# A change to a kernel

A Trainium2 kernel in Tile for eight cores. Each change is traced through the code before it is run; then its result is given, and at the end why.

## The inputs

From the reference program:

~~~python
D_MODEL = 1024
BATCH = 1
SEQ = 512
DEPTH = 1
SSM_HEADS = 16
SSM_HEAD_DIM = 64
SSM_D_INNER = SSM_HEADS * SSM_HEAD_DIM
SSM_GROUPS = 2
SSM_STATE = 128
SSM_CONV_DIM = SSM_D_INNER + 2 * SSM_GROUPS * SSM_STATE
GDN_HEADS = 8
GDN_HEAD_K = 128
GDN_HEAD_V = 128
GDN_K_DIM = GDN_HEADS * GDN_HEAD_K
GDN_V_DIM = GDN_HEADS * GDN_HEAD_V
GDN_QKV_DIM = 2 * GDN_K_DIM + GDN_V_DIM
CONV_K = 4
CHUNK = 64
FFN_HIDDEN = -(-8 * D_MODEL // (3 * 256)) * 256
EPS = 1e-6
IN_SPLIT_SIZES = (SSM_D_INNER, SSM_CONV_DIM, SSM_HEADS,
                  GDN_QKV_DIM, GDN_V_DIM, GDN_HEADS, GDN_HEADS,
                  D_MODEL, D_MODEL)
IN_DIM = sum(IN_SPLIT_SIZES)
IN_SPLIT_IDX = tuple(int(i) for i in np.cumsum(IN_SPLIT_SIZES)[:-1])
kernel_name = "hybrid_ssd_gdn_gated_merge_block"
_first_inputs = setup_float32
_narrow_inputs = setup_float32
~~~

The reference program's inputs, by name, type and shape, before any split over the cores:

~~~text
x: bfloat16 [1, 512, 1024]
norm_mix_w: bfloat16 [1, 1024]
w_in: bfloat16 [1, 1024, 8736]
ssm_conv_w: bfloat16 [1, 4, 1536]
ssm_conv_b: bfloat16 [1, 1536]
ssm_dt_bias: bfloat16 [1, 16]
ssm_a_log: bfloat16 [1, 16]
ssm_d: bfloat16 [1, 16]
ssm_norm_w: bfloat16 [1, 1024]
gdn_conv_w: bfloat16 [1, 4, 3072]
gdn_a_log: bfloat16 [1, 8]
gdn_dt_bias: bfloat16 [1, 8]
gdn_norm_w: bfloat16 [1, 128]
w_proj_ssm: bfloat16 [1, 1024, 1024]
w_proj_gdn: bfloat16 [1, 1024, 1024]
w_out: bfloat16 [1, 1024, 1024]
norm_ffn_w: bfloat16 [1, 1024]
w_ffn_in: bfloat16 [1, 1024, 5632]
w_ffn_down: bfloat16 [1, 2816, 1024]
final_norm_w: bfloat16 [1024]
~~~

## The kernel

This version passes the check below. Parts that the changes do not touch are left out, as marked.

~~~python
from concourse import mybir, bass
from concourse.alu_op_type import AluOpType as A
from concourse.replica_groups import PhysicalAddress, get_dma_mask_from_physical, logical_to_physical_core_id
F = mybir.ActivationFunctionType
BF = mybir.dt.bfloat16
F32 = mybir.dt.float32
SYNC = mybir.DependencyInfo(mybir.DependencyClass.Sync, mybir.DependencyReason.DATA)
NOSYNC = mybir.DependencyInfo(mybir.DependencyClass.NoSync, mybir.DependencyReason.SCHED_ONLY)
C_ZS, C_XS, C_B, C_C, C_DT = 0, 1024, 2048, 2304, 2560
C_Q, C_K, C_V = 2576, 3600, 4624
C_ZG, C_A, C_BETA = 5648, 6672, 6680
C_GS, C_GG = 6688, 7712
# ... lines 13 to 22 left out
def kernel(tc, ins, outs):
    nc = tc.nc
    V, S, PE, G = nc.vector, nc.scalar, nc.tensor, nc.gpsimd
# ... lines 26 to 28 left out
    def nosync(after, before):
        tc.add_manual_dep(after.ins, before.ins.name, NOSYNC, reason="act table phase")
    with tc.sbuf_pool(name="sb", bufs=1) as sb, tc.psum_pool(name="ps", bufs=1) as ps:
        _n = [0]
        def T(shape, dt=BF, name=None, tag=None, bufs=1):
            _n[0] += 1
            if tag:
                return sb.tile(shape, dt, name=name or f"t{_n[0]}", tag=tag, bufs=bufs)
            return sb.tile(shape, dt, name=name or f"t{_n[0]}")
        def TB(shape, dt=BF, name=None):
            return T(shape, dt, name, tag="two_k", bufs=24)
        def TT(shape=(128, 512), dt=BF):
            return T(list(shape), dt, tag="tmp", bufs=5)
        def P(tag, shape, dt=F32, bufs=2):
            _n[0] += 1
            return ps.tile(shape, dt, name=f"p{_n[0]}", tag=tag, bufs=bufs)
        gsR, ggR = T([128, 8, 64], name="gsR"), T([128, 8, 64], name="ggR")
# ... lines 46 to 51 left out
        with tc.collective(replica_groups=[list(range(8))], shared_outs=shared, sems=11) as cc:
            def a2a(dst, src, sem):
                inc = cc.remote_dma_broadcast_einops(dst[:], src[:], remote_sem=cc.sems[sem], rearrange="R p S f -> S p R f")
                cc.wait_inc(cc.sems[sem], inc, acquire=[dst[:]])
            def ag(dst, src, sem, pat):
                inc = cc.remote_dma_broadcast_einops(dst[:], src[:], remote_sem=cc.sems[sem], repeat=pat)
                cc.wait_inc(cc.sems[sem], inc, acquire=[dst[:]])
            ident = T([128, 128], name="ident")
            ones = T([128, 128], name="ones")
# ... lines 61 to 63 left out
            epsc = T([128, 2], F32, name="epsc")
# ... lines 65 to 68 left out
            xt = [TB([128, 1024], name=f"x{c}") for c in range(4)]
# ... lines 70 to 80 left out
            wab = T([128, 8, 4], name="wab")
# ... lines 82 to 86 left out
            alog = T([128, 3], name="alog")
# ... lines 88 to 94 left out
            srow = T([5, 3, 128], name="srow")
# ... lines 96 to 100 left out
            wload("B", grp * 128 + C_B)
            wload("C", grp * 128 + C_C)
            wload("zs", pid * 128 + C_ZS)
            wload("zg", pid * 128 + C_ZG)
            lrow = T([17, 128], name="lrow")
            nc.sync.dma_start(out=lrow[0:8], in_=ins["norm_ffn_w"][0].rearrange("(k p) -> k p", p=128))
            nc.sync.dma_start(out=lrow[8:16], in_=ins["ssm_norm_w"][0].rearrange("(k p) -> k p", p=128))
            nc.sync.dma_start(out=lrow[16:17], in_=ins["gdn_norm_w"][:, :])
            wload("gs", pid * 128 + C_GS)
            nc.sync.dma_start(out=dcol[0:64, :], in_=ins["ssm_d"][:, 0:1].to_broadcast([64, 1]))
            nc.sync.dma_start(out=dcol[64:128, :], in_=ins["ssm_d"][:, 1:2].to_broadcast([64, 1]))
            wload("gg", pid * 128 + C_GG)
            xo = TB([128, 1024], name="xo")
            nc.sync.dma_start(out=xo[0:64], in_=ins["x"][0, bass.ds(pid * 64, 64), :])
            fwb = T([128, 512], name="fwb")
            for h in range(2):
                nc.sync.dma_start(out=fwb[h * 64:(h + 1) * 64, :],
                                  in_=ins["final_norm_w"][h * 512:(h + 1) * 512].unsqueeze(0).to_broadcast([64, 512]))
            bulk = []
            def bload(**kw):
# ... lines 121 to 123 left out
                bulk.append(d)
                return d
            wps, wpg, wo = (T([128, 8, 1024], name=n) for n in ("wps", "wpg", "wo"))
            for t, key in ((wps, "w_proj_ssm"), (wpg, "w_proj_gdn"), (wo, "w_out")):
                src = ins[key][0].rearrange("(k p) c -> p k c", p=128)
                for k in range(8):
                    bload(out=t[:, k], in_=src[:, k])
# ... lines 131 to 136 left out
            G.affine_select(out=tri[:], in_=ones[:], pattern=[[1, 128]], compare_op=A.is_ge, fill=0.0,
                            base=0, channel_multiplier=-1)
            neg = T([128, 128], name="neg")
            V.memset(neg[:], 0.0)
            G.affine_select(out=neg[:], in_=neg[:], pattern=[[1, 128]], compare_op=A.is_ge, fill=-1e30,
                            base=0, channel_multiplier=-1)
            lmask = []
            for l in range(7):
                b = 1 << l
                m = T([128, 128], name=f"lm{l}")
                mv = m[:].rearrange("p (n h r) -> p n h r", h=2, r=b)
                V.memset(m[:], 0.0)
                V.memset(mv[:, :, 1, :], -1.0)
                nb = 128 // (2 * b)
                G.affine_select(out=m[:], in_=m[:], pattern=[[-2 * b, nb], [0, 2 * b]], compare_op=A.is_ge, fill=0.0,
                                base=0, channel_multiplier=1)
                G.affine_select(out=m[:], in_=m[:], pattern=[[2 * b, nb], [0, 2 * b]], compare_op=A.is_ge, fill=0.0,
                                base=b - 1, channel_multiplier=-1)
                lmask.append(m)
            Pb, M = [None], [None]
            for l in range(1, 7):
                MP = TB([128, 2, 4, 128], name=f"MP{l}")
                G.memset(MP[:, 1], 0.0)
                Pb.append(MP[:, 1])
                M.append(MP[:, 0])
            ub = [T([128, 515], name=f"u{i}") for i in range(2)]
# ... lines 163 to 371 stand in the diff
            V.tensor_tensor(Ut, M[0][:], b4(ident), op=A.add)
# ... lines 373 to 440 stand in the diff
                b = 1 << l
                for hf in range(2):
                    hs = slice(hf * 2, hf * 2 + 2)
                    pp = P(TAG[hf], [128, 2, 64])
                    for c in range(2):
# ... lines 446 to 452 stand in the diff
                    for c in range(2):
                        cg = hf * 2 + c
                        if l < 6:
                            rhs = Pb[l][:, cg].rearrange("p (n h r) -> p n h r", h=2, r=b)[:, :, 0, :]
                            PE.matmul(ptu[:, 0, c], lhsT=Ut[:, cg], rhs=rhs, start=True, stop=True)
                    for c in range(2):
                        cg = hf * 2 + c
                        rhs = Ut[:, cg].rearrange("p (n h r) -> p n h r", h=2, r=b)[:, :, 1, :]
                        PE.matmul(ptu[:, 1, c], lhsT=Pb[l][:, cg], rhs=rhs, start=True, stop=True)
                    if l < 6:
                        tv = ev(Tt[:, hs], b, 0)
# ... lines 464 to 490 stand in the diff
            Mh, Cg = [], []
            for h in range(2):
                m = T([128, 4, 128], name=f"Mh{h}")
# ... lines 494 to 513 stand in the diff
                    o = py[h * 64:(h + 1) * 64, c, :]
                    PE.matmul(o, lhsT=xdt[:, c, h, :], rhs=Mh[h][:, c, :], start=True, stop=(c == 0))
                    if c:
                        PE.matmul(o, lhsT=Sm[c][:, h, :], rhs=Cg[h][:, c * 128:(c + 1) * 128], start=False, stop=True)
# ... lines 518 to 575 stand in the diff
            def lact(*a, **kw):
                i = S.activation(*a, **kw)
                nosync(i, pl)
                return i
            lno = T([128, 512], F32, tag="f2k", bufs=2)
            lact(lno[:], pn[:], F.Ln, scale=1.0 / 128, bias=epsc[:, 1:2])
# ... lines 582 to 599 stand in the diff
            xoT = T([128, 8, 64], name="xoT")
            V.tensor_copy(xoT[:], pxo[:])
            sq = TT((128, 8, 64))
            V.tensor_tensor(sq[:], ysR[:], ysR[:], op=A.mult)
            psn = P("ms", [128, 2, 64])
            for g in range(2):
                for r in range(4):
                    PE.matmul(psn[:, g, :], lhsT=ones[:], rhs=sq[:, g * 4 + r, :], start=(r == 0), stop=(r == 3))
            lns = T([128, 2, 64], F32)
            i_ = S.activation(lns[:], psn[:], F.Ln, scale=1.0 / 512, bias=epsc[:, 0:1])
            nosync(i_, pl)
            rs = T([128, 2, 64])
            S.activation(rs[:], lns[:], F.Exp, scale=-0.5)
            ysw = TT((128, 8, 64))
            sn0 = 46
            V.tensor_tensor(ysw[:], ysR[:], cols[:, sn0:sn0 + 8].unsqueeze(2).to_broadcast([128, 8, 64]), op=A.mult)
            ysn = T([128, 2, 4, 64])
            V.tensor_tensor(ysn[:], ysw[:].rearrange("p (g r) f -> p g r f", g=2),
                            rs[:].unsqueeze(2).to_broadcast([128, 2, 4, 64]), op=A.mult)
            def tproj(wt, rhs, hf, tag):
                pm = P(tag, [128, 4, 64])
                for m in range(4):
                    for k in range(8):
                        mm = hf * 4 + m
                        PE.matmul(pm[:, m, :], lhsT=wt[:, k, mm * 128:(mm + 1) * 128], rhs=rhs(k), start=(k == 0), stop=(k == 7))
                return pm
            wd = [[None] * 8 for _ in range(3)]
            dsrc = ins["w_ffn_down"][0].rearrange("(r h) c -> h r c", h=352)
            def wdload(i, gate=None):
                t, r = i // 8, i % 8
                wd[t][r] = TB([128, 1024], name=f"wd{t}_{r}")
                d = bload(out=wd[t][r][0:HS[t]], in_=dsrc[t * 128:t * 128 + HS[t], r])
                if gate is not None:
# ... lines 633 to 635 left out
            m1, m2, mg = TT((128, 8, 64)), TT((128, 8, 64)), T([128, 8, 64], name="mg")
            for hf in range(2):
                hs = slice(hf * 4, hf * 4 + 4)
                pS_ = tproj(wps, lambda k: ysn[:, k // 4, k % 4, :], hf, "mm")
                V.tensor_tensor(m1[:, hs], pS_[:], gsR[:, hs], op=A.mult)
            for hf in range(2):
                hs = slice(hf * 4, hf * 4 + 4)
                pG_ = tproj(wpg, lambda k: ygR[:, k, :], hf, "mm")
                V.tensor_tensor(m2[:, hs], pG_[:], ggR[:, hs], op=A.mult)
                V.tensor_tensor(mg[:, hs], m1[:, hs], m2[:, hs], op=A.add)
            x2b = [T([128, 4, 64], name=f"x2b{i}") for i in range(2)]
            sq2 = TT((128, 8, 64))
            for hf in range(2):
                pm = P("cA" if hf == 0 else "cB", [128, 4, 64])
                for k0 in (0, 4):
                    for m in range(4):
                        mm = hf * 4 + m
                        for k in range(k0, k0 + 4):
                            PE.matmul(pm[:, m, :], lhsT=wo[:, k, mm * 128:(mm + 1) * 128], rhs=mg[:, k, :],
                                      start=(k == 0 and m == 0), stop=(k == 7), skip_group_check=True)
                V.tensor_tensor(x2b[hf][:], pm[:], xoT[:, hf * 4:hf * 4 + 4, :], op=A.add)
                V.tensor_tensor(sq2[:, hf * 4:hf * 4 + 4, :], x2b[hf][:], x2b[hf][:], op=A.mult)
                ag((x2A, x2B)[hf], x2b[hf], 4 + hf, "R p k f -> S p k R f")
            pr2 = P("ms", [128, 64])
# ... lines 660 to 674 left out
            for t in range(3):
                n = HS[t]
                pgu = []
                for gu in range(2):
                    pm = P("mm" if gu == 0 else "ms", [128, 512])
# ... lines 680 to 688 left out
                sg = TT()
# ... lines 690 to 699 left out
            for hf in range(2):
                o = pd[hf * 64:(hf + 1) * 64]
                for m in range(4):
                    PE.matmul(o[:, m * 128:(m + 1) * 128], lhsT=x2b[hf][:, m, :], rhs=ident[:], start=(m == 0), stop=False,
                              skip_group_check=True)
# ... lines 705 to 741 left out
~~~

## The check

Each version is built for the chip and then run in the instruction-level simulator with its race detector on. The run must end, and the outputs must be finite and agree with the reference within bounds. A version can fail by a data race, a semaphore race, a deadlock, NaN or inf, wrong values, a read of memory that it has not written, or a refusal by the build. The simulator fills memory that was never written with NaN and refuses most reads of bytes that still belong to an earlier tile. Tile gives a tile its slot at its first write; tiles of one tag take their slots in the order in which the code first writes them, while other ready work may be reordered; a deadlock over slots is found when the kernel is built.

## Change 1, to the kernel above

~~~diff
--- before.py
+++ after.py
@@ -163,209 +163,203 @@
             for t in ub:
                 V.memset(t[:, 0:3], 0.0)
             S.preload_act_table_set("natural_log_exp_and_others")
-            with tc.manual_schedule(engines={mybir.EngineType.PE, mybir.EngineType.DVE, mybir.EngineType.Activation}):
+            def nv(i):
+                return i.rearrange("p a b -> p (a b)")
+            ss = T([128, 5], F32, name="ss")
+            lnr, rst = T([128, 4], F32), T([128, 4], F32)
+            junkA, junkV = TB([128, 1024]), TB([128, 1024])
+            dr = [T([128, 128], name=f"dr{c}") for c in range(4)]
+            cols = T([128, 64], F32, name="cols")
+            hT = T([128, 8, 512], name="hT")
+            CW = {"q": 8, "k": 12, "v": 16, "xs": 20, "B": 26, "C": 32}
+            diag = {}
+            def mkdiag(nm, eng):
+                diag[nm] = T([128, 4, 128], name="dg_" + nm)
+                for j in range(4):
+                    cw = cols[:, CW[nm] + j:CW[nm] + j + 1]
+                    if eng is V:
+                        V.tensor_scalar(diag[nm][:, j, :], in0=ident[:], scalar1=cw, scalar2=None, op0=A.mult)
+                    else:
+                        G.tensor_scalar(diag[nm][:, j, :], in0=ident[:], scalar1=cw, scalar2=1.0, op0=A.mult, op1=A.mult)
+            def sqA(src, o):
+                S.activation(junkA[:, 0:src.shape[1]], src, F.Square, accum_out=o)
+            def sqV(src, o):
+                V.scalar_tensor_tensor(junkV[:, 0:src.shape[1]], in0=src, scalar=1.0, in1=src, op0=A.mult, op1=A.mult, accum_out=o)
+            def rscale(c):
+                S.activation(lnr[:, c:c + 1], ss[:, c:c + 1], F.Ln, scale=1.0 / 1024, bias=epsc[:, 0:1])
+                S.activation(rst[:, c:c + 1], lnr[:, c:c + 1], F.Exp, scale=-0.5)
+                V.tensor_scalar(dr[c][:], in0=ident[:], scalar1=rst[:, c:c + 1], scalar2=None, op0=A.mult)
+            def proj1(pm, nm, k):
+                PE.matmul(pm[:], lhsT=w[nm][:, k, :], rhs=hT[:, k, :], start=(k == 0), stop=(k == 7))
+            ENG = mybir.EngineType
+            with tc.manual_schedule(engines={ENG.PE, ENG.DVE, ENG.Activation}):
                 pwm = P("mm", [128, 512])
-                for i in range(10):
+                for i in range(12):
                     PE.matmul(pwm[:], lhsT=xt[0][:, 0:128], rhs=xt[0][:, 0:512], start=True, stop=True)
-                ss = T([128, 5], F32, name="ss")
-                lnr, rst = T([128, 4], F32), T([128, 4], F32)
-                junkA, junkV = TB([128, 1024]), TB([128, 1024])
-                def sqA(src, o):
-                    S.activation(junkA[:, 0:src.shape[1]], src, F.Square, accum_out=o)
-                def sqV(src, o):
-                    V.scalar_tensor_tensor(junkV[:, 0:src.shape[1]], in0=src, scalar=1.0, in1=src, op0=A.mult, op1=A.mult, accum_out=o)
-                dr = [T([128, 128], name=f"dr{c}") for c in range(4)]
-                def rscale(c):
-                    S.activation(lnr[:, c:c + 1], ss[:, c:c + 1], F.Ln, scale=1.0 / 1024, bias=epsc[:, 0:1])
-                    S.activation(rst[:, c:c + 1], lnr[:, c:c + 1], F.Exp, scale=-0.5)
-                    V.tensor_scalar(dr[c][:], in0=ident[:], scalar1=rst[:, c:c + 1], scalar2=None, op0=A.mult)
                 sqA(xt[0][:], ss[:, 0:1])
                 sqV(xt[1][:], ss[:, 1:2])
                 rscale(0)
                 sqA(xt[2][:], ss[:, 2:3])
                 rscale(1)
-                sqA(xt[3][:, 0:512], ss[:, 3:4])
-                sqV(xt[3][:, 512:1024], ss[:, 4:5])
+                sqV(xt[3][:, 0:512], ss[:, 3:4])
+                sqA(xt[3][:, 512:1024], ss[:, 4:5])
                 V.tensor_tensor(ss[:, 3:4], ss[:, 3:4], ss[:, 4:5], op=A.add)
                 rscale(2)
                 rscale(3)
                 pc = P("ms", [128, 64], BF)
-                cols = T([128, 64], F32, name="cols")
                 PE.transpose(pc[:, 0:8], nrow[:], ident[0:8, 0:8])
                 for b in range(3):
                     PE.transpose(pc[:, 8 + 4 * b:12 + 4 * b], grow[:, b, :], ident[0:4, 0:4])
                 V.tensor_copy(cols[:, 0:20], pc[:, 0:20])
-                CW = {"q": 8, "k": 12, "v": 16, "xs": 20, "B": 26, "C": 32}
-                diag = {}
-                def mkdiag(nm, eng):
-                    diag[nm] = T([128, 4, 128], name="dg_" + nm)
-                    for j in range(4):
-                        cw = cols[:, CW[nm] + j:CW[nm] + j + 1]
-                        if eng is V:
-                            V.tensor_scalar(diag[nm][:, j, :], in0=ident[:], scalar1=cw, scalar2=None, op0=A.mult)
-                        else:
-                            G.tensor_scalar(diag[nm][:, j, :], in0=ident[:], scalar1=cw, scalar2=1.0, op0=A.mult, op1=A.mult)
-                hT = T([128, 8, 512], name="hT")
                 pab = P("cA", [128, 4, 4])
+                pmk = P("mm", [128, 512])
+                def hproj(k):
+                    proj1(pmk, "k", k)
+                    for c in range(4):
+                        PE.matmul(pab[:, c, :], lhsT=hT[:, k, c * 128:(c + 1) * 128], rhs=wab[:, k, :],
+                                  start=(k == 0 and c == 0), stop=(k == 7), skip_group_check=True)
                 for k in range(8):
-                    pt = P("mm" if k % 2 else "ms", [128, 4, 128])
+                    pt = P("cB" if k % 2 else "ms", [128, 4, 128])
                     for c in range(4):
                         PE.matmul(pt[:, c, :], lhsT=xt[c][:, k * 128:(k + 1) * 128], rhs=dr[c][:], start=True, stop=True)
                     if k % 2:
-                        S.activation(hT[:, k, :], pt[:].rearrange("p a b -> p (a b)"), F.Copy, scale=cols[:, k:k + 1])
+                        S.activation(hT[:, k, :], nv(pt[:]), F.Copy, scale=cols[:, k:k + 1])
                     else:
-                        V.tensor_scalar(hT[:, k, :], in0=pt[:].rearrange("p a b -> p (a b)"), scalar1=cols[:, k:k + 1],
-                                        scalar2=None, op0=A.mult)
+                        V.tensor_scalar(hT[:, k, :], in0=nv(pt[:]), scalar1=cols[:, k:k + 1], scalar2=None, op0=A.mult)
+                    if k >= 3:
+                        hproj(k - 3)
+                for k in (5, 6, 7):
+                    hproj(k)
                 mkdiag("k", V)
-            for k in range(8):
-                for c in range(4):
-                    PE.matmul(pab[:, c, :], lhsT=hT[:, k, c * 128:(c + 1) * 128], rhs=wab[:, k, :],
-                              start=(k == 0 and c == 0), stop=(k == 7), skip_group_check=True)
-            def proj_half(pm, nm, k0, n=4):
-                for k in range(k0, k0 + n):
-                    PE.matmul(pm[:], lhsT=w[nm][:, k, :], rhs=hT[:, k, :], start=(k == 0), stop=(k == 7))
-            pmk = P("mm", [128, 512])
-            proj_half(pmk, "k", 0, 8)
+            man = tc.manual_schedule(engines={ENG.PE})
+            man.__enter__()
+            fillq = []
+            def fill(n=1):
+                for _ in range(n):
+                    if fillq:
+                        fillq.pop(0)()
+            st = {}
+            def f_proj(nm, post):
+                def f(k):
+                    if k == 0:
+                        st[nm] = P("mm", [128, 512])
+                    proj1(st[nm], nm, k)
+                    if k == 7 and post is not None:
+                        post(st[nm])
+                return [lambda k=k: f(k) for k in range(8)]
+            def f_conv(i, nm, post):
+                def f(j):
+                    if j == 0:
+                        st["c" + nm] = P("ms", [128, 512])
+                    PE.matmul(st["c" + nm][:], lhsT=diag[nm][:, j, :], rhs=ub[i][:, j:j + 512], start=(j == 0), stop=(j == 3))
+                    if j == 3:
+                        post(st["c" + nm])
+                return [lambda j=j: f(j) for j in range(4)]
+            def ucopy(i, pm, eng):
+                (S.copy if eng is S else V.tensor_copy)(ub[i][:, 3:515], pm[:])
             u4 = T([128, 4, 4], F32)
             V.tensor_tensor(u4[:, :, 0:3], pab[:, :, 0:3], bias4[:].unsqueeze(1).to_broadcast([128, 4, 3]), op=A.add)
             V.tensor_scalar(u4[:, :, 3], in0=pab[:, :, 3], scalar1=-1.0, scalar2=None, op0=A.mult)
+            ucopy(0, pmk, V)
             ab3, en3, l3, sp3 = (T([128, 4, 4], F32) for _ in range(4))
             ea = T([128, 3], F32)
             S.activation(ab3[:], u4[:], F.Abs)
             S.activation(en3[:], ab3[:], F.Exp, scale=-1.0)
             last_ln = S.activation(l3[:], en3[:], F.Ln, bias=1.0)
-            V.scalar_tensor_tensor(sp3[:], in0=u4[:], scalar=0.0, in1=l3[:], op0=A.max, op1=A.add)
-            gv = T([128, 3, 4], F32, name="gv")
-            ea_i = S.activation(ea[:], alog[:], F.Exp)
-            nosync(ea_i, last_ln)
-            V.scalar_tensor_tensor(gv[:], in0=sp3[:, :, 0:3].rearrange("p c h -> p h c"), scalar=-1.0,
-                                   in1=ea[:].unsqueeze(2).to_broadcast([128, 3, 4]), op0=A.mult, op1=A.mult)
-            ghi, glo = T([128, 3, 4]), T([128, 3, 4])
-            V.tensor_copy(ghi[:], gv[:])
-            V.tensor_tensor(glo[:], gv[:], ghi[:], op=A.subtract)
             pxt = S.preload_act_table_set("exp_and_others")
-            nosync(pxt, ea_i)
+            nosync(pxt, last_ln)
             explist = []
             def xact(*a, **kw):
                 i = S.activation(*a, **kw)
                 nosync(i, pxt)
                 explist.append(i)
                 return i
+            xact(ea[:], alog[:], F.Exp)
+            V.scalar_tensor_tensor(sp3[:], in0=u4[:], scalar=0.0, in1=l3[:], op0=A.max, op1=A.add)
+            gv = T([128, 3, 4], F32, name="gv")
+            V.scalar_tensor_tensor(gv[:], in0=sp3[:, :, 0:3].rearrange("p c h -> p h c"), scalar=-1.0,
+                                   in1=ea[:].unsqueeze(2).to_broadcast([128, 3, 4]), op0=A.mult, op1=A.mult)
+            ghi, glo = T([128, 3, 4]), T([128, 3, 4])
+            V.tensor_copy(ghi[:], gv[:])
+            V.tensor_tensor(glo[:], gv[:], ghi[:], op=A.subtract)
             beta = T([128, 4], F32)
             xact(beta[:], sp3[:, :, 3], F.Exp, scale=-1.0)
-            def ucopy(i, pm, eng):
-                if eng is S:
-                    S.copy(ub[i][:, 3:515], pm[:])
-                else:
-                    V.tensor_copy(ub[i][:, 3:515], pm[:])
-            def conv(i, nm):
-                pcv = P("mm", [128, 512])
-                for j in range(4):
-                    PE.matmul(pcv[:], lhsT=diag[nm][:, j, :], rhs=ub[i][:, j:j + 512], start=(j == 0), stop=(j == 3))
-                return pcv
-            ucopy(0, pmk, V)
-            pmq = P("mm", [128, 512])
-            proj_half(pmq, "q", 0, 8)
+            qf = f_proj("q", lambda pm: ucopy(1, pm, V))
+            for f in qf[0:4]:
+                f()
+            KQ = T([128, 2, 512], name="KQ")
+            def tsilu(dst, pcv):
+                th = T([128, 512], F32, tag="f2k", bufs=2)
+                xact(th[:], pcv[:], F.Tanh, scale=0.5)
+                V.scalar_tensor_tensor(dst, in0=th[:], scalar=1.0, in1=pcv[:], op0=A.add, op1=A.mult)
+            for f in f_conv(0, "k", lambda pcv: tsilu(KQ[:, 0, :], pcv)):
+                f()
             mkdiag("q", V)
+            for f in qf[4:8]:
+                f()
             pg = P("cB", [128, 2, 12])
             for i, m in enumerate((tri, ones)):
-                PE.matmul(pg[:, i, :], lhsT=m[:], rhs=ghi[:].rearrange("p a b -> p (a b)"), start=True, stop=False)
-                PE.matmul(pg[:, i, :], lhsT=m[:], rhs=glo[:].rearrange("p a b -> p (a b)"), start=False, stop=True)
-            cc3 = T([128, 3, 12], F32, name="cc3")
-            V.tensor_copy(cc3[:, 0, :], pg[:, 0, :])
-            V.tensor_copy(cc3[:, 2, :], pg[:, 1, :])
-            ngc = T([128, 12], F32)
-            V.tensor_scalar(ngc[:], in0=cc3[:, 0, :], scalar1=-1.0, scalar2=None, op0=A.mult)
-            V.tensor_tensor(cc3[:, 1, :], cc3[:, 2, :], cc3[:, 0, :], op=A.subtract)
-            EG, E = [None] * 3, [None] * 3
-            def eg_mm(h, tag):
+                PE.matmul(pg[:, i, :], lhsT=m[:], rhs=nv(ghi[:]), start=True, stop=False)
+                PE.matmul(pg[:, i, :], lhsT=m[:], rhs=nv(glo[:]), start=False, stop=True)
+            EG, E = [None] * 2, [None] * 3
+            def rows(h, tag):
                 pr = P(tag, [128, 4, 128])
                 for c in range(4):
                     PE.matmul(pr[:, c, :], lhsT=ghi[:, h, c:c + 1].to_broadcast([128, 128]), rhs=tri[:], start=(c == 0), stop=False,
                               skip_group_check=True)
                     PE.matmul(pr[:, c, :], lhsT=glo[:, h, c:c + 1].to_broadcast([128, 128]), rhs=tri[:], start=False, stop=True,
                               skip_group_check=True)
-                EG[h] = T([128, 512], name=f"EG{h}")
-                xact(EG[h][:], pr[:].rearrange("p a b -> p (a b)"), F.Exp)
                 return pr
-            def e_mm(h, pr):
+            def decay(h, pr):
                 PE.matmul(pr[:], lhsT=ident[:], rhs=neg[:].unsqueeze(1).to_broadcast([128, 4, 128]), start=False, stop=True,
                           skip_group_check=True)
                 E[h] = T([128, 4, 128], name=f"E{h}")
                 for c in range(4):
                     xact(E[h][:, c, :], pr[:, c, :], F.Exp, bias=ngc[:, h * 4 + c:h * 4 + c + 1])
-            pr2 = eg_mm(2, "cA")
-            KQ = T([128, 2, 512], name="KQ")
-            def tsilu(dst, pcv):
-                th = T([128, 512], F32, tag="f2k", bufs=2)
-                xact(th[:], pcv[:], F.Tanh, scale=0.5)
-                V.scalar_tensor_tensor(dst, in0=th[:], scalar=1.0, in1=pcv[:], op0=A.add, op1=A.mult)
-            pck = conv(0, "k")
-            e_mm(2, pr2)
-            tsilu(KQ[:, 0, :], pck)
-            ucopy(1, pmq, V)
-            ex3 = T([128, 3, 12], F32, name="ex3")
-            xact(ex3[:], cc3[:], F.Exp)
-            sqk = TT()
-            V.tensor_tensor(sqk[:], KQ[:, 0, :], KQ[:, 0, :], op=A.mult)
-            fillq = []
-            def fill(n=1):
-                for _ in range(n):
-                    if fillq:
-                        fillq.pop(0)()
-            st = {}
+            cc3 = T([128, 3, 12], F32, name="cc3")
+            ngc = T([128, 12], F32)
+            V.tensor_scalar(ngc[:], in0=pg[:, 0, :], scalar1=-1.0, scalar2=None, op0=A.mult)
+            V.tensor_copy(cc3[:, 0, :], pg[:, 0, :])
+            V.tensor_copy(cc3[:, 2, :], pg[:, 1, :])
+            V.tensor_tensor(cc3[:, 1, :], cc3[:, 2, :], cc3[:, 0, :], op=A.subtract)
+            pr2 = rows(2, "cA")
+            decay(2, pr2)
             silus = []
             pls = [None]
             def silu(o, i, **kw):
-                if pls[0] is None:
-                    pls[0] = S.preload_act_table_set("silu_and_others")
-                    for a in explist:
-                        nosync(pls[0], a)
                 a = S.activation(o, i, F.Silu, **kw)
                 nosync(a, pls[0])
                 silus.append(a)
                 return a
-            def f_proj(nm, post, n=4):
-                def first():
-                    st[nm] = P("mm", [128, 512])
-                    proj_half(st[nm], nm, 0, n)
-                fillq.append(first)
-                for k in range(n, 8, n):
-                    def f(k=k):
-                        proj_half(st[nm], nm, k, n)
-                        if k + n == 8:
-                            post(st[nm])
-                    fillq.append(f)
-            def f_conv(i, nm, post):
-                def f():
-                    post(conv(i, nm))
-                fillq.append(f)
-            def f_do(fn):
-                fillq.append(fn)
             vT, BT, CT, xsT = (T([128, 512], name=n) for n in ("vT", "BT", "CT", "xsT"))
             zg, zs = T([128, 512], name="zg"), T([128, 512], name="zs")
-            pss = P("ms", [128, 4])
-            pcq = conv(1, "q")
+            Bf = f_proj("B", lambda pm: ucopy(0, pm, S))
+            for f in Bf[0:3]:
+                f()
+            for f in f_conv(1, "q", lambda pcv: tsilu(KQ[:, 1, :], pcv)):
+                f()
+            sqk = TT()
+            V.tensor_tensor(sqk[:], KQ[:, 0, :], KQ[:, 0, :], op=A.mult)
+            AKk, AKq = T([128, 4, 128], name="AKk"), T([128, 4, 128], name="AKq")
+            pss = P("cB", [128, 4])
             for c in range(4):
                 PE.matmul(pss[:, c:c + 1], lhsT=sqk[:, c * 128:(c + 1) * 128], rhs=ones[:, 0:1], start=True, stop=True)
+            pk = P("cB", [128, 4, 128])
+            for c in range(4):
+                s_ = slice(c * 128, (c + 1) * 128)
+                PE.matmul(pk[:, c], lhsT=KQ[:, 0, s_], rhs=KQ[:, 0, s_], start=True, stop=True)
+            ex3 = T([128, 3, 12], F32, name="ex3")
+            xact(ex3[:], cc3[:], F.Exp)
             sse, rec, Dc, sqs = (T([128, 4], F32) for _ in range(4))
             V.tensor_scalar(sse[:], in0=pss[:], scalar1=4.0 * EPS, scalar2=None, op0=A.add)
             V.reciprocal(rec[:], sse[:])
             V.tensor_tensor(Dc[:], rec[:], beta[:], op=A.mult)
             G.tensor_tensor(sqs[:], sse[:], half[:], op=A.pow)
-            AKk, AKq = T([128, 4, 128], name="AKk"), T([128, 4, 128], name="AKq")
-            M[0] = TT((128, 4, 128))
-            for hf in range(2):
-                pk = P("cA" if hf == 0 else "cB", [128, 2, 128])
-                for c in range(2):
-                    s = slice((hf * 2 + c) * 128, (hf * 2 + c + 1) * 128)
-                    PE.matmul(pk[:, c], lhsT=KQ[:, 0, s], rhs=KQ[:, 0, s], start=True, stop=True)
-                for c in range(2):
-                    cg = hf * 2 + c
-                    V.scalar_tensor_tensor(AKk[:, cg], in0=pk[:, c], scalar=Dc[:, cg:cg + 1], in1=E[2][:, cg], op0=A.mult, op1=A.mult)
-            tsilu(KQ[:, 1, :], pcq)
+            for c in range(4):
+                V.scalar_tensor_tensor(AKk[:, c], in0=pk[:, c], scalar=Dc[:, c:c + 1], in1=E[2][:, c], op0=A.mult, op1=A.mult)
             def b4(t):
                 return t[:].unsqueeze(1).to_broadcast([128, 4, 128])
+            M[0] = TT((128, 4, 128))
             V.tensor_tensor(M[0][:], AKk[:], b4(lmask[0]), op=A.mult)
             UT = TB([128, 2, 4, 128], name="UT")
             Ut, Tt = UT[:, 0], UT[:, 1]
@@ -373,68 +367,68 @@
             V.tensor_tensor(M[1], AKk[:], b4(lmask[1]), op=A.mult)
             for l in range(2, 7):
                 (V if l < 4 else G).tensor_tensor(M[l], AKk[:], b4(lmask[l]), op=A.mult)
-            pq = P("ms", [128, 4, 128])
-            for c in range(4):
-                s = slice(c * 128, (c + 1) * 128)
-                PE.matmul(pq[:, c], lhsT=KQ[:, 0, s], rhs=KQ[:, 1, s], start=True, stop=True)
-            for c in range(4):
-                V.scalar_tensor_tensor(AKq[:, c], in0=pq[:, c], scalar=Dc[:, c:c + 1], in1=E[2][:, c], op0=A.mult, op1=A.mult)
+            for f in Bf[3:8]:
+                f()
+            def egs(h, tag):
+                pr = rows(h, tag)
+                EG[h] = T([128, 512], name=f"EG{h}")
+                xact(EG[h][:], nv(pr[:]), F.Exp)
+                return pr
+            pr0, pr1 = egs(0, "cA"), egs(1, "ms")
+            decay(0, pr0)
+            decay(1, pr1)
+            pls[0] = S.preload_act_table_set("silu_and_others")
+            for a in explist:
+                nosync(pls[0], a)
+            p2 = P("ms", [128, 64], BF)
+            for b in range(3):
+                PE.transpose(p2[:, 6 * b:6 * b + 5], srow[:, b, :], ident[0:5, 0:5])
+            PE.transpose(p2[:, 18:35], lrow[:], ident[0:17, 0:17])
+            V.tensor_copy(cols[:, 20:55], p2[:, 0:35])
+            for nm in ("B", "C", "v", "xs"):
+                mkdiag(nm, V)
             VK = T([128, 4, 2, 128], name="VK")
-            kd = T([128, 4, 128], name="kd")
+            kd, qn = T([128, 4, 128], name="kd"), T([128, 4, 128], name="qn")
             nege, kds = T([128, 4], F32), T([128, 4], F32)
             V.tensor_scalar(nege[:], in0=ex3[:, 0, 8:12], scalar1=-1.0, scalar2=None, op0=A.mult)
             V.tensor_tensor(kds[:], ex3[:, 1, 8:12], Dc[:], op=A.mult)
-            pkn = P("ms", [128, 4, 128], BF)
-            for c in range(4):
-                PE.transpose(pkn[:, c, :], KQ[:, 0, c * 128:(c + 1) * 128], ident[:])
-            for c in range(4):
-                V.tensor_scalar(VK[:, c, 1, :], in0=pkn[:, c, :], scalar1=nege[:, c:c + 1], scalar2=None, op0=A.mult)
-                S.activation(kd[:, c, :], pkn[:, c, :], F.Copy, scale=kds[:, c:c + 1])
-            qg = T([128, 512], name="qg")
-            G.tensor_tensor(qg[:], KQ[:, 1, :], EG[2][:], op=A.mult)
+            dgq = T([128, 4, 128], name="dgq")
+            for c in (1, 2, 3):
+                G.tensor_scalar(dgq[:, c], in0=ident[:], scalar1=ex3[:, 0, 8 + c:9 + c], scalar2=1.0, op0=A.mult, op1=A.mult)
             qsq = T([128, 512], name="qsq")
-            S.activation(qsq[:], KQ[:, 1, :], F.Square, scale=0.064)
-            def cols2():
-                p2 = P("ms", [128, 64], BF)
-                for b in range(3):
-                    PE.transpose(p2[:, 6 * b:6 * b + 5], srow[:, b, :], ident[0:5, 0:5])
-                PE.transpose(p2[:, 18:35], lrow[:], ident[0:17, 0:17])
-                V.tensor_copy(cols[:, 20:55], p2[:, 0:35])
-                for nm in ("B", "C", "xs", "v"):
-                    mkdiag(nm, V)
-            f_proj("B", lambda pm: ucopy(0, pm, S))
-            f_do(cols2)
-            prs = {}
-            f_do(lambda: prs.__setitem__(0, eg_mm(0, "ms")))
-            f_do(lambda: e_mm(0, prs[0]))
-            f_proj("C", lambda pm: ucopy(1, pm, V))
-            f_conv(0, "B", lambda pcv: silu(BT[:], pcv[:], bias=cols[:, 30:31]))
-            f_do(lambda: prs.__setitem__(1, eg_mm(1, "ms")))
-            f_do(lambda: e_mm(1, prs[1]))
-            f_proj("xs", lambda pm: ucopy(0, pm, V))
-            f_conv(1, "C", lambda pcv: silu(CT[:], pcv[:], bias=cols[:, 36:37]))
-            f_proj("v", lambda pm: ucopy(1, pm, S))
-            f_conv(0, "xs", lambda pcv: silu(xsT[:], pcv[:], bias=cols[:, 24:25]))
-            f_conv(1, "v", lambda pcv: silu(vT[:], pcv[:]))
-            f_proj("zs", lambda pm: silu(zs[:], pm[:]))
+            G.tensor_tensor(qsq[:], KQ[:, 1, :], KQ[:, 1, :], op=A.mult)
+            fillq += f_proj("C", lambda pm: ucopy(1, pm, V))
+            fillq += f_conv(0, "B", lambda pcv: silu(BT[:], pcv[:], bias=cols[:, 30:31]))
+            vf = f_proj("v", lambda pm: ucopy(0, pm, S))
+            fillq += vf[0:4]
+            fillq += f_conv(1, "C", lambda pcv: silu(CT[:], pcv[:], bias=cols[:, 36:37]))
+            fillq += vf[4:8]
+            xf = f_proj("xs", lambda pm: ucopy(1, pm, V))
+            fillq += xf[0:4]
+            fillq += f_conv(0, "v", lambda pcv: silu(vT[:], pcv[:]))
+            fillq += xf[4:8]
+            zf = f_proj("zs", lambda pm: silu(zs[:], pm[:]))
+            fillq += zf[0:4]
+            fillq += f_conv(1, "xs", lambda pcv: silu(xsT[:], pcv[:], bias=cols[:, 24:25]))
+            fillq += zf[4:8]
             def zgpost(pm):
                 silu(zg[:], pm[:])
                 G.tensor_scalar(zg[:], in0=zg[:], scalar1=cols[:, 54:55], scalar2=1.0, op0=A.mult, op1=A.mult)
-            def gpost(pm, nm, dst, sem):
-                th = T([128, 512], F32, tag="f2k", bufs=2)
-                t_ = S.activation(th[:], pm[:], F.Tanh, scale=0.5)
-                nosync(t_, pls[0])
-                silus.append(t_)
-                sg = T([128, 8, 64], name="sg_" + nm)
-                G.tensor_scalar(sg[:].rearrange("p a b -> p (a b)"), in0=th[:], scalar1=0.5, scalar2=0.5, op0=A.mult, op1=A.add)
-                a2a(dst, sg, sem)
+            fillq += f_proj("zg", zgpost)
             TAG = ("cA", "cB")
+            fill(2)
             for hf in range(2):
                 pt = P(TAG[hf], [128, 2, 128])
                 for c in range(2):
                     PE.matmul(pt[:, c], lhsT=Ut[:, hf * 2 + c], rhs=ident[:], start=True, stop=True)
                 S.copy(Tt[:, hf * 2:hf * 2 + 2], pt[:])
-            fill(1)
+            pkn = P("ms", [128, 4, 128], BF)
+            for c in range(4):
+                PE.transpose(pkn[:, c, :], KQ[:, 0, c * 128:(c + 1) * 128], ident[:])
+            for c in range(4):
+                V.tensor_scalar(VK[:, c, 1, :], in0=pkn[:, c, :], scalar1=nege[:, c:c + 1], scalar2=None, op0=A.mult)
+                S.activation(kd[:, c, :], pkn[:, c, :], F.Copy, scale=kds[:, c:c + 1])
+            fill(2)
             def ev(ap3, b, odd):
                 return ap3.rearrange("p c (n h r) -> p c n h r", h=2, r=b)[:, :, :, odd, :]
             for l in range(1, 7):
@@ -446,7 +440,7 @@
                         rhs = Tt[:, hf * 2 + c].rearrange("p (n h r) -> p n h r", h=2, r=b)[:, :, 0, :]
                         PE.matmul(pp[:, c], lhsT=M[l][:, hf * 2 + c], rhs=rhs, start=True, stop=True)
                     S.copy(ev(Pb[l][:, hs], b, 0), pp[:].rearrange("p c (n r) -> p c n r", r=b))
-                fill(2 if l % 2 else 1)
+                fill(3 if l % 2 else 2)
                 for hf in range(2):
                     hs = slice(hf * 2, hf * 2 + 2)
                     ptu = P(TAG[hf], [128, 2, 2, 64])
@@ -464,27 +458,39 @@
                         V.tensor_tensor(tv, ptu[:, 0].rearrange("p c (n r) -> p c n r", r=b), tv, op=A.add)
                     uv = ev(Ut[:, hs], b, 1)
                     V.tensor_tensor(uv, ptu[:, 1].rearrange("p c (n r) -> p c n r", r=b), uv, op=A.add)
-                fill(2)
-            pvn = P("cB", [128, 4, 128], BF)
+                if l == 2:
+                    pq = P("ms", [128, 4, 128])
+                    for c in range(4):
+                        s_ = slice(c * 128, (c + 1) * 128)
+                        PE.matmul(pq[:, c], lhsT=KQ[:, 0, s_], rhs=KQ[:, 1, s_], start=True, stop=True)
+                    for c in range(4):
+                        V.scalar_tensor_tensor(AKq[:, c], in0=pq[:, c], scalar=Dc[:, c:c + 1], in1=E[2][:, c], op0=A.mult, op1=A.mult)
+                if l == 3:
+                    pqn = P("ms", [128, 4, 128], BF)
+                    for c in (1, 2, 3):
+                        PE.transpose(pqn[:, c, :], KQ[:, 1, c * 128:(c + 1) * 128], ident[:])
+                    S.copy(qn[:, 1:4], pqn[:, 1:4])
+                fill(3 if l % 2 else 2)
+            pvn = P("ms", [128, 4, 128], BF)
             for c in range(4):
                 PE.transpose(pvn[:, c, :], vT[:, c * 128:(c + 1) * 128], ident[:])
             for c in range(4):
                 V.tensor_scalar(VK[:, c, 0, :], in0=pvn[:, c, :], scalar1=sqs[:, c:c + 1], scalar2=None, op0=A.mult)
-            while fillq:
-                fill(1)
             pbn = P("ms", [128, 4, 128], BF)
             for c in range(4):
                 PE.transpose(pbn[:, c, :], BT[:, c * 128:(c + 1) * 128], ident[:])
             Bn = T([128, 4, 128], name="Bn")
-            pxn = P("ms", [128, 4, 2, 64], BF)
-            for c in range(4):
-                PE.transpose(pxn[:, c].rearrange("p a b -> p (a b)"), xsT[:, c * 128:(c + 1) * 128], ident[:])
-            last_bn = S.copy(Bn[:], pbn[:])
-            xdt, xdec = T([128, 4, 2, 64], name="xdt"), T([128, 4, 2, 64], name="xdec")
-            last_sb = V.tensor_tensor(xdt[:], pxn[:], sp3[:, :, 0:2].unsqueeze(3).to_broadcast([128, 4, 2, 64]), op=A.mult)
-            fill(1)
-            G.tensor_tensor(xdec[:], xdt[:], ex3[:, 1, 0:8].rearrange("p (h c) -> p c h", h=2).unsqueeze(3).to_broadcast([128, 4, 2, 64]),
-                            op=A.mult)
+            S.copy(Bn[:], pbn[:])
+            fill(3)
+            XW = T([128, 4, 2, 128], name="XW")
+            for hf in range(2):
+                px = P(TAG[hf], [128, 2, 2, 128])
+                for c in range(2):
+                    PE.matmul(px[:, c], lhsT=Ut[:, hf * 2 + c], rhs=VK[:, hf * 2 + c], start=True, stop=True)
+                if hf == 0:
+                    S.copy(XW[:, 0:2], px[:])
+                else:
+                    V.tensor_copy(XW[:, 2:4], px[:])
             pcb = P("ms", [128, 4, 128])
             for c in range(4):
                 PE.matmul(pcb[:, c, :], lhsT=BT[:, c * 128:(c + 1) * 128], rhs=CT[:, c * 128:(c + 1) * 128], start=True, stop=True)
@@ -494,20 +500,66 @@
                 V.tensor_tensor(m[:], pcb[:], E[h][:], op=A.mult)
                 Mh.append(m)
                 cg = T([128, 512], name=f"Cg{h}")
-                cgi = G.tensor_tensor(cg[:], CT[:], EG[h][:], op=A.mult)
+                G.tensor_tensor(cg[:], CT[:], EG[h][:], op=A.mult)
                 Cg.append(cg)
+            fill(3)
+            Sg = [None] + [T([128, 128], name=f"Sg{c}") for c in range(1, 4)]
+            Ph = T([128, 2, 128], name="Ph")
+            pS = P("cA", [128, 128])
+            pPh = P("cB", [128, 2, 128])
+            PE.matmul(pS[:], lhsT=kd[:, 0], rhs=XW[:, 0, 0], start=True, stop=True)
+            for c in (1, 2):
+                PE.matmul(pPh[:, c - 1], lhsT=XW[:, c, 1], rhs=kd[:, c], start=True, stop=True)
+            S.copy(Sg[1][:], pS[:])
+            for c in (1, 2):
+                V.scalar_tensor_tensor(Ph[:, c - 1], in0=ident[:], scalar=ex3[:, 2, 8 + c:9 + c], in1=pPh[:, c - 1],
+                                       op0=A.mult, op1=A.add)
+            pZ = P("cB", [128, 3, 128])
+            for c in (1, 2, 3):
+                PE.matmul(pZ[:, c - 1], lhsT=XW[:, c, 1], rhs=AKq[:, c], start=True, stop=False)
+                PE.matmul(pZ[:, c - 1], lhsT=qn[:, c], rhs=dgq[:, c], start=False, stop=True)
+            Z = T([128, 3, 128], name="Z")
+            S.copy(Z[:], pZ[:])
+            pxn = P("ms", [128, 4, 2, 64], BF)
+            for c in range(4):
+                PE.transpose(nv(pxn[:, c]), xsT[:, c * 128:(c + 1) * 128], ident[:])
+            xdt, xdec = T([128, 4, 2, 64], name="xdt"), T([128, 4, 2, 64], name="xdec")
+            last_sb = V.tensor_tensor(xdt[:], pxn[:], sp3[:, :, 0:2].unsqueeze(3).to_broadcast([128, 4, 2, 64]), op=A.mult)
+            last_pool = G.tensor_tensor(xdec[:], xdt[:], ex3[:, 1, 0:8].rearrange("p (h c) -> p c h", h=2).unsqueeze(3).to_broadcast([128, 4, 2, 64]),
+                            op=A.mult)
+            fill(2)
+            for c in (1, 2):
+                pS_ = P("cA", [128, 128])
+                PE.matmul(pS_[:], lhsT=kd[:, c], rhs=XW[:, c, 0], start=True, stop=False)
+                PE.matmul(pS_[:], lhsT=Ph[:, c - 1], rhs=Sg[c][:], start=False, stop=True)
+                S.copy(Sg[c + 1][:], pS_[:])
+                fill(2)
+            po = P("cB", [128, 4, 128])
+            for c in range(4):
+                PE.matmul(po[:, c, :], lhsT=XW[:, c, 0], rhs=AKq[:, c], start=True, stop=(c == 0))
+                if c:
+                    PE.matmul(po[:, c, :], lhsT=Sg[c][:], rhs=Z[:, c - 1], start=False, stop=True)
+            osq = TT()
+            S.activation(osq[:], nv(po[:]), F.Square, scale=0.5)
             pst = P("ms", [128, 3, 128])
             for c in range(3):
-                PE.matmul(pst[:, c, :], lhsT=Bn[:, c, :], rhs=xdec[:, c].rearrange("p a b -> p (a b)"), start=True, stop=True)
-            fill(1)
+                PE.matmul(pst[:, c, :], lhsT=Bn[:, c, :], rhs=nv(xdec[:, c]), start=True, stop=True)
             Sm = [None] * 4
             Sm[1] = T([128, 2, 64], name="Sm1")
-            S.copy(Sm[1][:].rearrange("p a b -> p (a b)"), pst[:, 0, :])
+            S.copy(nv(Sm[1][:]), pst[:, 0, :])
             for c in (1, 2):
                 Sm[c + 1] = T([128, 2, 64], name=f"Sm{c + 1}")
                 for h in range(2):
                     V.scalar_tensor_tensor(Sm[c + 1][:, h, :], in0=Sm[c][:, h, :], scalar=ex3[:, 2, h * 4 + c:h * 4 + c + 1],
                                            in1=pst[:, c, h * 64:(h + 1) * 64], op0=A.mult, op1=A.add)
+            pn = P("cA", [128, 512])
+            sd128 = T([128, 128], name="sd128")
+            V.tensor_scalar(sd128[:], in0=ones[:], scalar1=0.064 * 0.064, scalar2=None, op0=A.mult)
+            PE.matmul(pn[:], lhsT=sd128[:], rhs=qsq[:], start=True, stop=False)
+            fill(2)
+            PE.matmul(pn[:], lhsT=ones[:], rhs=osq[:], start=False, stop=True)
+            while fillq:
+                fill(1)
             py = P("ms", [128, 4, 128])
             for c in range(4):
                 for h in range(2):
@@ -518,58 +570,10 @@
             ysum = TT()
             dcf = T([128, 1], F32)
             nosync(V.tensor_copy(dcf[:], dcol[:]), last_sb)
-            V.scalar_tensor_tensor(ysum[:], in0=xsT[:], scalar=dcf[:], in1=py[:].rearrange("p a b -> p (a b)"), op0=A.mult, op1=A.add)
+            V.scalar_tensor_tensor(ysum[:], in0=xsT[:], scalar=dcf[:], in1=nv(py[:]), op0=A.mult, op1=A.add)
             ys = T([128, 8, 64], name="ys")
-            V.tensor_tensor(ys[:].rearrange("p a b -> p (a b)"), ysum[:], zs[:], op=A.mult)
+            V.tensor_tensor(nv(ys[:]), ysum[:], zs[:], op=A.mult)
             a2a(ysR, ys, 0)
-            f_proj("zg", zgpost)
-            f_proj("gs", lambda pm: gpost(pm, "gs", gsR, 1))
-            f_proj("gg", lambda pm: gpost(pm, "gg", ggR, 2))
-            XW = T([128, 4, 2, 128], name="XW")
-            for hf in range(2):
-                px = P(TAG[1 - hf], [128, 2, 2, 128])
-                for c in range(2):
-                    PE.matmul(px[:, c], lhsT=Ut[:, hf * 2 + c], rhs=VK[:, hf * 2 + c], start=True, stop=True)
-                if hf == 0:
-                    S.copy(XW[:, 0:2], px[:])
-                else:
-                    V.tensor_copy(XW[:, 2:4], px[:])
-            fill(1)
-            Sg = [None] + [T([128, 128], name=f"Sg{c}") for c in range(1, 4)]
-            Ph = T([128, 2, 128], name="Ph")
-            pS = P("cA", [128, 3, 128])
-            pPh = P("cB", [128, 2, 128])
-            PE.matmul(pS[:, 0], lhsT=kd[:, 0], rhs=XW[:, 0, 0], start=True, stop=True)
-            for c in (1, 2):
-                PE.matmul(pPh[:, c - 1], lhsT=XW[:, c, 1], rhs=kd[:, c], start=True, stop=True)
-            S.copy(Sg[1][:], pS[:, 0])
-            for c in (1, 2):
-                V.scalar_tensor_tensor(Ph[:, c - 1], in0=ident[:], scalar=ex3[:, 2, 8 + c:9 + c], in1=pPh[:, c - 1],
-                                       op0=A.mult, op1=A.add)
-            pZ = P("cB", [128, 3, 128])
-            for c in (1, 2, 3):
-                PE.matmul(pZ[:, c - 1], lhsT=XW[:, c, 1], rhs=AKq[:, c], start=True, stop=True)
-            Z = T([128, 3, 128], name="Z")
-            V.tensor_tensor(Z[:], pZ[:], qg[:, 128:512].rearrange("p (a b) -> p a b", a=3), op=A.add)
-            fill(1)
-            for c in (1, 2):
-                pS_ = P("cA", [128, 128])
-                PE.matmul(pS_[:], lhsT=kd[:, c], rhs=XW[:, c, 0], start=True, stop=False)
-                PE.matmul(pS_[:], lhsT=Ph[:, c - 1], rhs=Sg[c][:], start=False, stop=True)
-                S.copy(Sg[c + 1][:], pS_[:])
-                fill(1)
-            po = P("cB", [128, 4, 128])
-            for c in range(4):
-                PE.matmul(po[:, c, :], lhsT=XW[:, c, 0], rhs=AKq[:, c], start=True, stop=(c == 0))
-                if c:
-                    PE.matmul(po[:, c, :], lhsT=Sg[c][:], rhs=Z[:, c - 1], start=False, stop=True)
-            osq = TT()
-            S.activation(osq[:], po[:].rearrange("p a b -> p (a b)"), F.Square, scale=0.5)
-            pn = P("cA", [128, 512])
-            PE.matmul(pn[:], lhsT=ones[:], rhs=qsq[:], start=True, stop=False)
-            PE.matmul(pn[:], lhsT=ones[:], rhs=osq[:], start=False, stop=True)
-            while fillq:
-                fill(1)
             pl = S.preload_act_table_set("natural_log_exp_and_others")
             for a in silus:
                 nosync(pl, a)
@@ -582,18 +586,30 @@
             Rg = T([128, 512], name="Rg")
             lact(Rg[:], lno[:], F.Exp, scale=-0.5)
             yt = TT()
-            V.scalar_tensor_tensor(yt[:], in0=po[:].rearrange("p a b -> p (a b)"), scalar=0.5, in1=Rg[:], op0=A.mult, op1=A.mult)
+            V.scalar_tensor_tensor(yt[:], in0=nv(po[:]), scalar=0.5, in1=Rg[:], op0=A.mult, op1=A.mult)
             yg = T([128, 8, 64], name="yg")
-            V.tensor_tensor(yg[:].rearrange("p a b -> p (a b)"), yt[:], zg[:], op=A.mult)
+            V.tensor_tensor(nv(yg[:]), yt[:], zg[:], op=A.mult)
             a2a(ygR, yg, 3)
             pair = T([128, 128], F32, name="pair")
             nosync(V.tensor_copy(pair[:], ident[:]), last_sb)
             V.tensor_copy(pair[0:64, 64:128], ident[0:64, 0:64])
             V.tensor_copy(pair[64:128, 0:64], ident[64:128, 64:128])
+            gl = None
+            for nm, dst, sem in (("gs", gsR, 1), ("gg", ggR, 2)):
+                for f in f_proj(nm, None):
+                    f()
+                e1 = T([128, 512], F32, tag="f2k", bufs=2)
+                V.tensor_scalar(e1[:], in0=st[nm][:], scalar1=-80.0, scalar2=None, op0=A.max)
+                lact(e1[:], e1[:], F.Exp, scale=-1.0)
+                lact(e1[:], e1[:], F.Ln, bias=1.0)
+                sg = T([128, 8, 64], name="sg_" + nm)
+                lact(nv(sg[:]), e1[:], F.Exp, scale=-1.0)
+                a2a(dst, sg, sem)
+            man.__exit__(None, None, None)
             for k in range(8):
                 wi = G.tensor_scalar(wf[:, k].rearrange("p a b -> p (a b)"), in0=wf[:, k].rearrange("p a b -> p (a b)"),
                                 scalar1=cols[:, 38 + k:39 + k], scalar2=1.0, op0=A.mult, op1=A.mult)
-                nosync(wi, cgi)
+                nosync(wi, last_pool)
             pxo = P("ms", [128, 8, 64], BF)
             for k in range(8):
                 PE.transpose(pxo[:, k, :], xo[0:64, k * 128:(k + 1) * 128], ident[0:64, 0:64])
~~~

### Trace

1. The hunks, in order.
   - Hunk 1 (old 163 to 371): helpers are hoisted and the k projection is interleaved with the transposes (`pmk` in tag "mm", `pt` in "cB"/"ms"). PE goes under a manual schedule until `man.__exit__`. `fillq` becomes a list of single-matmul closures. The decay rows, `ngc`, `cc3`, the B projection and the convolutions move.
   - Hunk 2: the silu table is preloaded at a fixed place, and `cols[:, 20:55]` and the diags move out of the queue. `qn`, `dgq` and a GpSimd `qsq` are new. The queue is C, conv B, v, conv C, xs, conv v, zs, conv xs, zg.
   - Hunks 3 and 4: fill counts change. `pq` (l==2) and `pqn` (l==3) enter the loop. `XW`, `Sg`, `Z` and `po` move ahead of the SSM output, `pxn` moves after `Z`, and `pn` is split around a fill.
   - Hunks 5 and 6: the old block is removed. The gs and gg gates are computed with Exp/Ln after `ygR`, and `wi` is ordered after `last_pool`.

2. First stretch: who writes `hT[:, k]` before `hproj(k)`? At k=3 the loop writes `hT[:, 3]` and calls `hproj(0)`. At k=7 it calls `hproj(4)`, and the tail calls 5, 6 and 7. Each slice is written earlier in the code. `pab` uses `start=(k == 0 and c == 0)`. By the Trainium skill's PSUM page, that start clears the bits of the whole bank, so the later columns overwrite once and then add. `pmk` is another tile in "mm". This closes.

3. Are `ub` and the convolutions in order? `pmk` is copied to `ub[0]` and q to `ub[1]`. Conv k runs before `Bf[7]` posts B into `ub[0]`, and conv q runs before C posts into `ub[1]`. In the queue, conv B (`ub[0]`) precedes `vf[7]`, which writes `ub[0]`. Conv C precedes `xf[7]`, which writes `ub[1]`. Each overwrite follows its readers in code order, which the tile dependencies enforce.

4. Is any dropped name still read? `EG` has two entries, and `rows(2, "cA")` writes no EG. The former `EG[2]` reader, `qg`, is replaced by `qn`/`dgq`, both written for c = 1, 2, 3 and read only there. `pls[0]` is assigned before the first `fill(2)`, so `silu` finds it. `ngc` is read by `decay(2, pr2)`, which is called after its write. These close.

5. `qsq` is now a GpSimd product of two SBUF tiles, legal since no PSUM is touched. The factor 0.064² moves into `sd128`, written by V before the `pn` matmul. Both matmuls of `pn` go to one bank with start on the first only, and the `fill(2)` between them writes "mm" tiles. This also closes.

6. With single-matmul fills, a convolution may stay open in "ms" across another "ms" tile; does that jam two slots? Queue indices, eight per projection and four per conv: C 0–7, conv B 8–11, v 12–15, conv C 16–19, v 20–23, xs 24–27, conv v 28–31, xs 32–35, zs 36–39, conv xs 40–43, zs 44–47, zg 48–55.

7. Running the pops. The first `fill(2)` takes 0–1, and the one after `pkn` takes 2–3.
   - l=1: 4–6, then 7–9. Conv B is left open at 9.
   - l=2: 10–11 close it. `pq` is allocated, then 12–13.
   - l=3: 14–16 open conv C. `pqn` is allocated while it is open, then 17–19 close it.
   - l=4: 20–21 and 22–23.
   - l=5: 24–26 and 27–29, with conv v open.
   - l=6: 30–31 close conv v, then 32–33.

   At l=3 the "ms" order is conv B, `pq`, conv C, `pqn`. `pqn` takes the slot of `pq`, whose readers are V instructions issued already, so no cycle arises there.

8. Do the consumers of the silu results come after their posts? `post` runs only at `if j == 3`, so a result exists only once a conv's last closure is popped.
   - `pvn` reads `vT`, posted at 31. After the loop, 0–33 have gone, so it is written.
   - `pbn` reads `BT`, posted at 11, also written.
   - `pcb` and `Cg` read `CT`, posted at 19, written.

9. `xsT` is posted at index 43. After `S.copy(Bn[:], pbn[:])` there is `fill(3)`: 34–36. After the `Mh`/`Cg` loop there is another `fill(3)`: 37–39. Total popped: 2 + 2 + (6 + 4) × 3 + 3 + 3 = 40, that is 0–39.

10. From that second `fill(3)` to `pxn` the printed lines are `Sg`, `Ph`, `pS`, `pPh`, `pZ` and `Z`, with no fill. Next comes `PE.transpose(nv(pxn[:, c]), xsT[:, c * 128:(c + 1) * 128], ident[:])`. Conv xs (40–43) has not started. The `silu(xsT[:], ...)` closure is popped later: `fill(2)` after `xdec` takes 40–41, and the first `fill(2)` in the `Sg` loop takes 42–43.

11. Could another line write `xsT` first? The only writer is that silu closure; the declaration `vT, BT, CT, xsT = (T([128, 512], ...)` writes nothing. Could the scheduler move the silu ahead? PE is under `manual_schedule`, so the conv matmuls stay behind the transposes. The silu is traced after the read, so it would be ordered as a write after that read. In the old code `while fillq: fill(1)` stood before `pxn`; the drain now stands after `pn`. The read therefore has no writer before it.

12. Remaining places, briefly. `e1` clamps at -80 before `Exp(scale=-1)`, so the exponent argument is at most 80, finite in fp32. The SSM output `py` comes after the drain, so its `xsT` and `zs` exist by then. `zg` is also written before `yg`.

13. Weighing: the slot pattern, the table order and the `ub` reuse close. The `pxn` transposes read a tile whose only write is issued four queue entries later, on every schedule. This would be met as a read of never-written memory. NaN in `xdt` would be only its consequence, and a complaint from the build about a tile with no writer is the alternative form.

Verdict before the run: it reads memory that it has not written, or goes out of bounds (chance of passing: 4 in 100).

### Result

The version produced NaN or inf.

~~~text
concourse.bass_interp.WorkerFailure: Worker process crashed during simulation: 1 (exit code 1), 2 (exit code 1), 3 (exit code 1), 4 (exit code 1), 5 (exit code 1), 6 (exit code 1), 7 (exit code 1), 8 (exit code 1)
Worker 1 raised bass_rust.NonfiniteError: p198_911 has 65536 nan elements, 100%
(The other workers' errors are in this exception's `raised`, and on stderr.)
~~~

## Trying a fix

Steps 9 to 11 hold. The message's 65536 NaN elements, 100%, are 128 × 512, the size of `pxn`, so p198 is likely that tile. The repair must pop entries 40 to 43 before the transposes; `fill(4)` after `Z` does so, and keeps the single-matmul queue.

~~~diff
--- before.py
+++ after.py
@@ -521,4 +521,5 @@
             Z = T([128, 3, 128], name="Z")
             S.copy(Z[:], pZ[:])
+            fill(4)
             pxn = P("ms", [128, 4, 2, 64], BF)
             for c in range(4):
~~~

Forty entries are gone by `Z`, so `fill(4)` issues the whole conv xs and its silu before `pxn`. The "ms" order becomes `pcb`, conv xs, `pxn`, `pst`; each slot's earlier readers already stand in the code, so no cycle arises. Twelve entries remain for later fills and the drain. The risk is a second fault behind the NaN, in the `qn`/`dgq` product or the Exp/Ln gates; both look right on reading, so a pass is likely. Chance of passing: 84 in 100.

The patched version passed the check.

The pass confirms that popping entries 40 to 43 before `pxn` is enough, and it exposes no second fault. It does not show which tile p198 is, nor prove `qn`/`dgq` or the Exp/Ln gates alone; the patched version was not run on a chip. The patch cures the fault and keeps the change. It takes four of the eight closures that the final drain would otherwise pop: it leaves 52 to 55 there, not 48 to 55.

## Why change 1 failed

The rule comes from the code and the check: queued work runs only when `fill` pops it, and never-written memory holds NaN. A tile whose only write sits in a queued closure must have that closure popped before its first reader.

Before the change, the counted fills had already emptied the queue ahead of `pxn`, which protected the read of `xsT`; `while fillq:` stood there too.

A chip would be harmed (not run): the transposes would take whatever bytes stood in the slot of `xsT`, so `xdt` and the SSM states built from it would be wrong.

The trace in hindsight. The cause was right; the form of the report was not. Steps 9 and 10 decided it.

Step 13 is false in "This would be met as a read of never-written memory": the run stopped on NaN elements in one PSUM tile, likely `pxn`, and the message does not name `xdt`. The complaint from the build that it allowed for did not come.

Step 1 is false in "Hunks 5 and 6": the diff has seven hunks. `Sg`, `Z`, `po` and `pn` are in the fifth; the removed block is mostly in the sixth, and the gates and `wi` are in the seventh.

Step 5 is false in "a GpSimd product of two SBUF tiles": `G.tensor_tensor(qsq[:], KQ[:, 1, :], KQ[:, 1, :], op=A.mult)` squares one slice of one tile; its conclusion, that no PSUM is touched, stands.

The failing run, with the pass of the patched version, settles the doubt of step 11 about an earlier writer or a reordered silu.

To carry over. When a change replaces a full drain of a queue of deferred closures by counted pops, number the closures and check that the one holding each tile's only write is popped before the tile's first reader.
